# A change to a kernel

A Trainium2 kernel in raw Bass. Each change is traced through the code before it is run; then its result is given, and at the end why.

## The inputs

From the reference program:

~~~python
D_MODEL = 1024
BATCH = 1
SEQ = 512
DEPTH = 2
N_MIXERS = 3
BLOCK = 128
ROPE_THETA = 500000.0
ROPE_FRAC = 4
EPS = 1e-6
NEG_INF = -1e30
A_HEADS = 8
A_QK_DIM = 128
A_ROPE_DIM = A_QK_DIM // ROPE_FRAC
A_NOPE_DIM = A_QK_DIM - A_ROPE_DIM
A_V_DIM = 128
A_KV_RANK = 256
IDX_HEADS = 16
IDX_DIM = 64
TOPK_MAX = 256
B_HEADS = 16
B_KV_HEADS = 4
B_HEAD_DIM = 64
B_WINDOW = 128
C_HEADS = 8
C_HEAD_DIM = 128
C_BRANCHES = ((128, 1), (512, 4), (2048, 16))
MEM_LEN = 256
MEM_HEADS = 4
MEM_HEAD_DIM = 64
MEM_WIDTH = MEM_HEADS * MEM_HEAD_DIM
D_FF = 2816
CONV_WIDTH = 3
MIX_WIDTH = 1024
OUT_IN = MIX_WIDTH + MEM_WIDTH
A_SPLITS = (A_HEADS * A_QK_DIM, A_KV_RANK, A_ROPE_DIM, IDX_HEADS * IDX_DIM, IDX_DIM, IDX_HEADS, MEM_WIDTH)
B_SPLITS = (B_HEADS * B_HEAD_DIM, B_KV_HEADS * B_HEAD_DIM, B_KV_HEADS * B_HEAD_DIM, MEM_WIDTH)
C_SPLITS = (C_HEADS * C_HEAD_DIM, C_HEADS * C_HEAD_DIM, C_HEADS * C_HEAD_DIM, MEM_WIDTH)
N_A = len(range(0, DEPTH, N_MIXERS))
DEPTH_2 = 1
def setup_inputs(seed=0):
    out = dict(first_inputs(seed))
    for name, value in second_inputs(seed + 1).items():
        if name != "x":
            out[name + "_2"] = value
    return out
def setup_inputs(seed=0):
    import zlib
    import numpy as np
    out = dict(_drawn_inputs(seed))
    spreads = {}
    factors = {'g_mem': 8.0,
     'a_kv_norm': 8.0,
     'b_sinks': 22.042,
     'f_conv_b': 3.744,
     'b_mod_2': 3.682,
     'g_pre1_2': 3.705,
     'g_post1_2': 4.058,
     'g_pre2_2': 2.72,
     'g_post2_2': 4.01,
     'sink_2': 8.0,
     'conv_b_2': 25.784,
     'g_ffn': 3.285}
    for name, (base, spread) in spreads.items():
        noise = np.random.default_rng([zlib.crc32(name.encode()), seed]).standard_normal(out[name].shape)
        drawn = base * np.exp(spread * noise) if base else spread * noise
        out[name] = __import__('jax').numpy.asarray(drawn.astype(out[name].dtype))
    for name, factor in factors.items():
        out[name] = (out[name] * factor).astype(out[name].dtype)
    return out
~~~

## The kernel

This version passes the check below. Parts that the changes do not touch are left out, as marked.

~~~python
import math
from contextlib import ExitStack
import numpy as np
import concourse.bass as bass
from concourse import mybir
F32 = mybir.dt.float32
F32R = mybir.dt.float32r
I32 = mybir.dt.int32
ALU = mybir.AluOpType
ACT = mybir.ActivationFunctionType
AX = mybir.AxisListType
P = 128
S = 512
ROWT = S // P
D = 1024
DC = D // P
MEM = 256
# ... lines 18 to 26 left out
IDX_HEADS = 16
KV_RANK = 256
# ... lines 29 to 43 left out
def constants():
# ... lines 45 to 51 left out
    put("ident", np.eye(P, dtype=np.float32))
# ... lines 53 to 62 left out
    d = p % 64
    inv = np.float32(10000.0) ** (-(2.0 * (d % 16)).astype(np.float32) / np.float32(32))
    at = np.where((d < 32)[:, None], (s // 64)[None, :], (s % 64)[None, :]).astype(np.float32)
    ang = at * inv[:, None]
    sgn = np.where(d % 32 < 16, -1.0, 1.0)[:, None]
    axial = np.stack([np.cos(ang), np.sin(ang) * sgn], 1).astype(np.float32)
    i = np.arange(S)
    ang = 2 * np.pi * ((i[:, None] * i[None, :]) % S) / S
    rows = np.concatenate([np.cos(ang), -np.sin(ang)], 1) / math.sqrt(S * P)
# ... lines 72 to 78 stand in the diff
          ("b_in", 7, 2048, [2, 4, 2, 2, 2, 2, 2]), ("b_out", 8, 1280, 1),
          ("up10", HALF, 2048, 2), ("dn10", 8, HALF * P, 1), ("up11", HALF, 2048, 2), ("dn11", 8, HALF * P, 1),
          ("ctx", 1, 2048, 3),
          ("c_in", 13, 2048, [2, 2, 5] + [2] * 10),
          ("merge", 4, 2048, 4), ("c_out", 4, 2048, 2),
          ("up20", HALF, 2048, 2), ("dn20", 8, HALF * P, 1), ("up21", HALF, 2048, 2), ("dn21", 8, HALF * P, 1)]
def units(w, width):
    k, n = w.shape
    return w.reshape(k // P, P, n // width, width).transpose(2, 1, 0, 3).reshape(n // width, P, -1)
def lay_out(x):
# ... lines 89 to 92 left out
    q, ckv, kr, qi, ki, wi, qm = np.split(a, np.cumsum([1024, 256, 32, 1024, 64, 16]).tolist(), axis=1)
    misc = np.concatenate([kr, wi, np.zeros((D, 80), np.float32), ki, ki], 1)
    w["a_in"] = units(np.concatenate([ckv, misc, qi, q, qm], 1), 256)
    w["mod"] = x["w_mod_2"][0].T.reshape(24, 2, P, D).transpose(0, 2, 1, 3).reshape(24, P, 2 * D)
    uk = x["a_w_uk"][0]
    w["uk"] = units(np.concatenate([np.zeros((KV_RANK, 8, 32), np.float32), uk], 2).reshape(KV_RANK, 1024), 1024)
    w["uv"] = units(x["a_w_uv"][0].reshape(KV_RANK, 1024), 1024)
# ... lines 100 to 103 left out
    bq = b[:, :1024].reshape(D, 16, 64)[:, pair16].reshape(D, 1024)
    w["b_in"] = units(np.concatenate([b[:, 1024:1536], bq, b[:, 1536:]], 1), 256)
    bo = x["b_w_out"][0]
    w["b_out"] = units(np.concatenate([bo[:1024].reshape(16, 64, D)[pair16].reshape(1024, D), bo[1024:]]), P)
    ups = [x["f_w_up"][0], x["f_w_up"][1], x["w_up_2"][0]]
    downs = [x["f_w_down"][0], x["f_w_down"][1], x["w_down_2"][0]]
    for l in range(3):
        up = ups[l].reshape(DC, P, 2, FC, P).transpose(3, 1, 0, 2, 4).reshape(FC, P, 2048)
# ... lines 112 to 138 left out
class Phase:
# ... lines 140 to 142 left out
        self.split = split
        self.done = None
        self.free = None
    def before(self, u):
        return sum(self.tiles[:u]) if isinstance(self.tiles, list) else u * self.tiles
# ... lines 148 to 150 left out
class Chain:
    def __init__(self, eng, sem):
        self.eng, self.sem, self.n, self.off = eng, sem, 0, 0
    def step(self, ins):
        ins.then_inc(self.sem, 1)
        self.n += 1
        self.eng.wait_ge(self.sem, self.off + self.n)
# ... lines 158 to 177 left out
def program(nc, wdram, params_d, const_d, axial_d, rows_d, x_d, mem_d, ctx_d, cond_d, pos_d, out_d):
    ctx = ExitStack()
    with ctx:
        def sem(name):
            return ctx.enter_context(nc.semaphore(name))
# ... lines 183 to 185 left out
        XT = at("xT", 0, [DC, S])
        HH, HL = at("h_hi", 16, [10, S], F32R), at("h_lo", 36, [10, S], F32R)
        RAW = [at(f"raw{i}", 56 + 8 * i, [2048]) for i in range(2)]
        HI = [at(f"w_hi{i}", 72 + 8 * i, [2048], F32R) for i in range(2)]
        LO = [at(f"w_lo{i}", 88 + 8 * i, [2048], F32R) for i in range(2)]
        R = 104
        MEMT = at("memT", R, [DC, MEM])
        MEMH, MEML = at("mem_hi", R + 16, [DC, MEM], F32R), at("mem_lo", R + 24, [DC, MEM], F32R)
        AQ = at("a_q", R, [8, S])
        AQI, AK = at("a_q_idx", R + 16, [8, S]), at("a_k", R + 16, [8, S])
        CKV, KIDX, KROPE = at("c_kv", R + 32, [2, S]), at("k_idx", R + 36, [S]), at("k_rope", R + 38, [S])
        AV = at("a_v", R + 32, [ROWT, 1024])
        PICK = at("picked", R + 48, [3, S])
        CH, CL = at("c_hi", R + 56, [2, S], F32R), at("c_lo", R + 60, [2, S], F32R)
        WIDX = at("w_idx", R + 54, [ROWT, IDX_HEADS])
        QM = at("q_mem", R + 184 - 104 + 10, [2, S])
        GH, GL = at("g_hi", R, [HALF, S], F32R), at("g_lo", R + 22, [HALF, S], F32R)
        MODW, COND = [at(f"mod_w{i}", R + 44 + 8 * i, [2, D]) for i in range(2)], at("conditions", R + 60, [2, D])
# ... lines 204 to 207 left out
        GA, GF = at("gate_a", R, [8, S]), at("gate_f", R + 16, [8, S])
        CQ, FT = at("c_q", R + 32, [4, S]), at("f_t", R + 40, [4, S])
# ... lines 210 to 217 left out
        DFT = at("dft_rows", R + 64, [ROWT, 1024])
        T = at("work", R + 80, [7, S])
        TW = at("work_flat", R + 80, [7 * S])
# ... lines 221 to 233 left out
        ps = ctx.enter_context(nc.psum_tensor("psum", [P, 8 * S], F32))
        def bank(b, a=0, z=S):
            return ps[:, b * S + a:b * S + z]
        def par(name, k, n=1):
            return PRM[:, PCOL[name] + k:PCOL[name] + k + n]
        def cst(name, n=1, off=0):
            return CST[:, CCOL[name] + off:CCOL[name] + off + n]
        PH, land, split = {}, 0, 0
        for name, n, size, tiles in STREAM:
            ph = PH[name] = Phase(name, n, size, tiles, land, split)
            ph.done, ph.free = sem(f"{name}_done"), sem(f"{name}_read")
# ... lines 245 to 248 left out
        raw_landed = [sem("raw_landed0"), sem("raw_landed1")]
        hi_ready, lo_ready = sem("w_hi_ready"), sem("w_lo_ready")
        NORMS = {}
        nb = sc = 0
        for i, (name, nch, rows, splits) in enumerate([
                ("mem", 8, MEM, True), ("mix0", 8, S, True), ("ckv", 2, S, True), ("ffn0", 8, S, True),
                ("mix1", 8, S, True), ("ffn1", 8, S, True), ("final", 8, S, False), ("ctx", 8, MEM, True),
                ("pre1", 8, S, True), ("post1", 8, S, False), ("pre2", 8, S, True), ("post2", 8, S, False)]):
# ... lines 257 to 259 left out
        square_ready, square_used, root_ready = sem("square_ready"), sem("square_used"), sem("root_ready")
        scaled_ready, h_hi_ready, h_ready = sem("scaled_ready"), sem("h_hi_ready"), sem("h_ready")
        x_ready = sem("x_ready")
# ... lines 263 to 285 left out
        a_range = add_steps(
            [dict(nh=1, nk=(t + 1) * P, mask=cst("le", P) if t == 0 else PICK[:, t - 1, 0:(t + 1) * P],
                  scale=128 ** -0.5, sink=None,
# ... lines 289 to 302 left out
        def c_step(c, j, t):
            rows = slice(64 * j, 64 * j + 64)
# ... lines 305 to 307 left out
            kx = [CKX[rows, b * P:(b + 1) * P] for b in range(2)]
# ... lines 309 to 311 left out
            elif t == ROWT - 1:
# ... lines 313 to 316 left out
            return dict(nh=1, nk=n * P, mask=cst(mask, n * P), scale=0.125, sink=par("sink_c", 2 * c + j, 1),
                        qk=[(b * P, q, ks[b]) for b in range(n)], pv=[vs], out=[(64 * j, 64, t)])
        c_range = add_steps([c_step(c, j, t) for c in range(4) for j in range(2) for t in range(ROWT)],
                            2 * ROWT, [whole(c, CO) for c in range(4)])
# ... lines 321 to 323 left out
        def wide(s):
            return 640 if s >= c_range[0] else S
# ... lines 326 to 332 left out
        scores_done, max_ready, exp_done, p_ready = sem("scores_done"), sem("max_ready"), sem("exp_done"), sem("p_ready")
        turned_done, turned_ready, pv_done = sem("turned_done"), sem("turned_ready"), sem("pv_done")
        o_hi_ready, o_ready = sem("o_hi_ready"), sem("o_ready")
        def flushed(rng):
            return steps[rng[1] - 1]["flush"] + 1
        load_const, load_x, load_mem = sem("load_const"), sem("load_x"), sem("load_mem")
        load_ctx, load_tab = sem("load_ctx"), sem("load_tables")
        ones_ready, tables_ready = sem("ones_ready"), sem("tables_ready")
# ... lines 341 to 346 stand in the diff
        f1_done, f1_ready, f2_done, f2_hi, four_ready = (sem(n) for n in (
            "f1_done", "f1_ready", "f2_done", "f2_hi_ready", "four_ready"))
        gates_ready = sem("gates_ready")
        m_ready, m_hi, m_lo = sem("m_ready"), sem("m_hi_ready"), sem("m_lo_ready")
        vec_steps, act_steps = sem("vector_steps"), sem("scalar_steps")
        out_landed = sem("out_landed")
        block = ctx.enter_context(nc.Block())
        @block.sync
        def _(sp):
# ... lines 356 to 359 left out
            for ph in order:
                def load(i, j, ph=ph):
                    slot = (ph.land + j) % 2
                    if isinstance(i, int) and i == 0:
                        occupant_read(ph.land + j)
                    else:
                        sp.wait_ge(lo_ready, 2 * i + (j - 1 + ph.split))
                    u = 2 * i + j
                    src = wdram[ph.name][u] if isinstance(u, int) else \
                        wdram[ph.name][bass.ds(u, 1), :, :].rearrange("a p n -> p (a n)")
                    sp.dma_start(RAW[slot][:, 0:ph.size], src).then_inc(raw_landed[slot], 16)
                each_unit(sp, ph.n, load)
            for c in range(DC):
                sp.wait_ge(x_ready, XR["post2"] + c + 1)
                sp.dma_start(out_d[:, c, :], XT[:, c, :]).then_inc(out_landed, 16)
            sp.wait_ge(out_landed, 16 * DC)
        @block.gpsimd
        def _(pool):
            pool.memset(ONES[:], 1.0).then_inc(ones_ready, 1)
            for ph in order:
                def low(i, j, ph=ph):
                    slot = (ph.split + j) % 2
                    pool.wait_ge(hi_ready, 2 * i + (j + ph.split + 1))
                    nc.gpsimd.tensor_tensor(LO[slot][:, 0:ph.size], RAW[slot][:, 0:ph.size],
                                            HI[slot][:, 0:ph.size].bitcast(F32), ALU.subtract).then_inc(lo_ready, 1)
                each_unit(pool, ph.n, low)
        @block.scalar
        def _(act):
            chain = Chain(act, act_steps)
            def hi_unit(ph, i, j):
                slot = (ph.split + j) % 2
                act.wait_ge(raw_landed[slot], i * 16 + 16 * ((ph.land + j) // 2 + 1))
                if not isinstance(i, int) or i > 0:
                    act.wait_ge(ph.done, ph.before(2 * i + j - 1))
                elif ph.split + j >= 2:
                    g = ph.split + j - 2
                    q = max((q for q in order if q.split <= g), key=lambda q: q.split)
                    act.wait_ge(q.done, q.before(g - q.split + 1))
                nc.scalar.activation(HI[slot][:, 0:ph.size], RAW[slot][:, 0:ph.size], ACT.Copy).then_inc(hi_ready, 1)
            def next_hi(ph, i, j):
                if isinstance(i, int) and 2 * i + j == ph.n - 1:
                    k = order.index(ph) + 1
                    if ph.name != "a_in" and k < len(order):
                        hi_unit(order[k], 0, 0)
                elif j == 0:
                    hi_unit(ph, i, 1)
                else:
# ... lines 407 to 420 stand in the diff
                nc.scalar.activation(T[:, 2, 0:rows], bank(4, 0, rows), ACT.Sqrt, bias=cst("eps"),
                                     scale=1.0 / width).then_inc(root_ready, 1)
                if free is not None:
# ... lines 424 to 431 stand in the diff
            def attend(rng, between=None):
                lo, hi = rng
                def exps(s):
                    st, W = steps[s], steps[s]["nk"]
                    act.wait_ge(max_ready, s + 1)
                    if st["mask"] is None and s >= 3:
                        act.wait_ge(turned_done, s - 2)
                    for n in range(st["nh"]):
                        sm = TW[:, probs_at(s) + n * W:probs_at(s) + (n + 1) * W]
                        src = sm if st["mask"] is not None else ps[:, scores_at(s, n):scores_at(s, n) + W]
                        last = nc.scalar.activation(sm, src, ACT.Exp, bias=ST[:, s % 2, 2 + n:3 + n], scale=st["scale"],
# ... lines 443 to 447 left out
                def turned(s):
                    W = steps[s]["nk"] * steps[s]["nh"]
                    act.wait_ge(turned_done, s + 1)
# ... lines 451 to 453 left out
                    ins = nc.scalar.activation(TW[:, d:d + min(W, S)], bank(6, 0, min(W, S)), ACT.Copy)
                    if W > S:
                        a0 = scores_at(s, 1) + S - P
                        ins = nc.scalar.activation(TW[:, d + S:d + W], ps[:, a0:a0 + P], ACT.Copy)
                    ins.then_inc(turned_ready, 1)
                def flush(s):
# ... lines 460 to 462 left out
                    src = bank(7) if len(out.shape) == 2 else bank(7).rearrange("p (h n) -> p h n", h=4)
                    nc.scalar.activation(out, src, ACT.Copy).then_inc(o_hi_ready, 1)
# ... lines 465 to 476 left out
            def ffn_up(ph, first):
                def body(i, j):
                    next_hi(ph, i, j)
                    act.wait_ge(conv_ready, 2 * i + (j + 1 + first))
                    nc.scalar.activation(T[:, 2 + j, :], T[:, j, :], ACT.Silu).then_inc(silu_ready, 1)
                each_unit(act, ph.n, body)
            act.dma_start(MEMT[:], mem_d).then_inc(load_mem, 16)
            act.dma_start(CST[:], const_d).then_inc(load_const, 16)
# ... lines 485 to 521 stand in the diff
                W = (t + 1) * P
                for h in range(IDX_HEADS):
                    act.wait_ge(idx_done, n + 1)
                    if n >= 2:
                        act.wait_ge(idx_summed, n - 1)
                    nc.scalar.activation(T[:, n % 2, 0:W], bank(4 + n % 3, 0, W), ACT.Relu).then_inc(relu_ready, 1)
                    for tile in range(finished(FILL_IDX, n - 1) if n else 0, finished(FILL_IDX, n)):
                        if tile % 2:
                            hi_split(ph.split + 8 + tile // 2)
                    n += 1
            for c in range(2):
                act.wait_ge(ph.done, ph.before(10) + c + 1)
                nc.scalar.activation(QM[:, c, :], bank(c), ACT.Copy).then_inc(qkv_ready, 1)
            hi_split(ph.split + 12)
            uk, uv = PH["uk"], PH["uv"]
            for h in range(8):
                act.wait_ge(uk.done, h + 1)
                nc.scalar.activation(AK[:, h, :], bank(h % 4), ACT.Copy).then_inc(uk.free, 1)
                act.wait_ge(uk.free, h + 1)
                nc.scalar.activation(AK[0:32, h, :], KROPE[0:32, :], ACT.Copy).then_inc(qkv_ready, 1)
            act.wait_ge(qkv_ready, 11)
            for n in range(8):
                act.wait_ge(uv.done, n + 1)
                nc.scalar.activation(AV[:, n // 2, (n % 2) * S:(n % 2 + 1) * S], bank(n % 4), ACT.Copy).then_inc(uv.free, 1)
# ... lines 546 to 575 left out
            for u in range(3):
                next_hi(ph, u // 2, u % 2)
                if u == 1:
                    for t in range(ROWT):
                        act.wait_ge(ph.done, ph.before(1) + t + 1)
                        nc.scalar.activation(BV[:, t, :], bank(4 + t, 0, 256), ACT.Copy).then_inc(qkv_ready, 1)
            hi_split(ph.split + 4)
            def b_between(k):
                for tile in range(min(finished(FILL_B, k - 1) if k else 0, 8), min(finished(FILL_B, k), 8)):
                    if tile >= 6:
                        act.wait_ge(ph.done, ph.before(6) + tile - 5)
                        nc.scalar.activation(QM[:, tile - 6, :], bank(tile - 6), ACT.Copy).then_inc(qkv_ready, 1)
                    if tile % 2 and tile < 6:
                        hi_split(ph.split + 5 + tile // 2)
            attend(b_all, b_between)
            stream_only(PH["b_out"])
            norm("ffn1", lambda k: XT[:, k, :], lambda k: [(PH["b_out"].free, k + 1)], free=[(PH["b_out"].done, 8)])
            ffn(1, 22)
            act.wait_ge(o_ready, flushed(bm_range))
            act.dma_start(AXC[:], axial_d[:, 0, :]).then_inc(load_tab, 16)
            act.dma_start(AXS[:], axial_d[:, 1, :]).then_inc(load_tab, 16)
            act.wait_ge(PH["dn11"].done, 8)
            act.dma_start(CTXT[:], ctx_d).then_inc(load_ctx, 16)
            norm("final", lambda k: XT[:, k, :], lambda k: [(PH["dn11"].free, k + 1)])
            norm("ctx", lambda k: CTXT[:, k, :], lambda k: [(load_ctx, 16), (x_ready, 8)], free=[])
            ph = PH["ctx"]
            next_hi(ph, 0, 0)
            act.wait_ge(ph.done, 1)
            nc.scalar.activation(CKX[:], bank(0, 0, MEM), ACT.Copy).then_inc(ph.free, 1)
            for t in range(2):
                act.wait_ge(ph.done, t + 2)
                nc.scalar.activation(CVX[:, t, :], bank(1 + t, 0, P), ACT.Copy).then_inc(ph.free, 1)
            norm("pre1", lambda k: XT[:, k, :], lambda k: [(x_ready, XR["final"] + k + 1)], free=[(ph.done, 3)])
            ph = PH["c_in"]
            for u in range(3):
                next_hi(ph, u // 2, u % 2)
                if u == 2:
                    for t in range(ROWT):
                        act.wait_ge(ph.done, ph.before(2) + t + 2)
# ... lines 615 to 620 stand in the diff
                    if tile < 4:
                        dst = FT[:, tile, :]
                    else:
                        dst = (GA if tile < 12 else GF)[:, (tile - 4) % 8, :]
                    nc.scalar.activation(dst, bank(tile % 2), ACT.Copy).then_inc(ph.free, 1)
                    if tile % 2 and tile // 2 < 9:
# ... lines 627 to 637 stand in the diff
                    if g >= 2:
                        act.wait_ge(f2_done, g - 1)
                    nc.scalar.activation(F1[g % 2][:, 2 * t2:2 * t2 + 2, :],
# ... lines 641 to 646 stand in the diff
                for c in range(2):
                    m = 2 * u + c
                    act.wait_ge(m_ready, m + 1)
                    nc.scalar.activation(MH[:, m, :], T[:, 4 + m % 2, :], ACT.Copy).then_inc(m_hi, 1)
            stream_only(PH["c_out"])
            norm("post1", lambda k: Y[:, k, :], lambda k: [(PH["c_out"].free, k + 1)])
            norm("pre2", lambda k: XT[:, k, :], lambda k: [(x_ready, XR["post1"] + k + 1)], free=[(PH["c_out"].done, 8)])
            ffn(2, 44)
            norm("post2", lambda k: Y2[:, k, :], lambda k: [(PH["dn21"].free, k + 1)])
        @block.vector
        def _(v):
            chain = Chain(v, vec_steps)
            step = chain.step
            def norm(name, src, gain, shift=None, dst=(HH, HL), into=None):
                i, nch, rows, b, s = NORMS[name]
                v.wait_ge(root_ready, i + 1)
                step(nc.vector.reciprocal(T[:, 3, 0:rows], T[:, 2, 0:rows]))
                def low(k):
                    v.wait_ge(h_hi_ready, s + k + 1)
                    nc.vector.tensor_tensor(dst[1][:, k, 0:rows], T[:, 4 + k % 2, 0:rows],
                                            dst[0][:, k, 0:rows].bitcast(F32), ALU.subtract).then_inc(h_ready, 1)
                for k in range(nch):
                    if into is not None:
                        out = src(k) if into == "self" else T[:, 4 + k % 2, 0:rows]
                        ins = nc.vector.scalar_tensor_tensor(out=out, in0=src(k), scalar=gain(k), in1=T[:, 3, 0:rows],
                                                             op0=ALU.mult, op1=ALU.mult)
                        if into == "self":
                            ins.then_inc(x_ready, 1)
                        else:
                            step(ins)
                            nc.vector.tensor_tensor(XT[:, k, :], XT[:, k, :], out, ALU.add).then_inc(x_ready, 1)
                        continue
                    t = T[:, 4 + k % 2, 0:rows]
                    if k >= 2:
                        v.wait_ge(h_ready, s + k - 1)
                    ins = nc.vector.scalar_tensor_tensor(out=t, in0=src(k), scalar=gain(k), in1=T[:, 3, 0:rows],
                                                         op0=ALU.mult, op1=ALU.mult)
                    if shift is not None:
                        step(ins)
                        ins = nc.vector.tensor_scalar(t, t, shift(k), None, ALU.add)
                    ins.then_inc(scaled_ready, 1)
                    if k >= 1:
                        low(k - 1)
                if into is None:
                    low(nch - 1)
            ropes = []
            def rope(src, dst, cos, sin, half, done, count, n=P, swapped=None):
# ... lines 694 to 703 left out
                nc.vector.tensor_tensor(dst, dst, sw, ALU.add).then_inc(done, 1)
            def attend(rng, between=None):
                lo, hi = rng
                def maxes(s):
# ... lines 708 to 711 left out
                    if s >= 3:
                        v.wait_ge(turned_done, s - 2)
                    o = ST[:, s % 2, :]
                    for n in range(st["nh"]):
                        src = ps[:, scores_at(s, n):scores_at(s, n) + W]
                        if st["mask"] is None:
                            ins = nc.vector.tensor_reduce(o[:, n:n + 1], src, AX.X, ALU.max)
                        else:
                            ins = nc.vector.tensor_tensor_reduce(
# ... lines 721 to 724 left out
                    if st["sink"] is None:
                        nc.vector.tensor_scalar(o[:, 2:2 + nh], o[:, 0:nh], -st["scale"], None, ALU.mult).then_inc(max_ready, 1)
                    else:
                        step(nc.vector.scalar_tensor_tensor(out=o[:, 8:8 + nh], in0=o[:, 0:nh], scalar=st["scale"],
                                                            in1=st["sink"], op0=ALU.mult, op1=ALU.max))
                        nc.vector.tensor_scalar(o[:, 2:2 + nh], o[:, 8:8 + nh], -1.0, None, ALU.mult).then_inc(max_ready, 1)
                def probs(s):
# ... lines 732 to 737 left out
                    for n in range(nh):
                        sm = TW[:, probs_at(s) + n * W:probs_at(s) + (n + 1) * W]
                        ins = nc.vector.tensor_scalar(sm, sm, o[:, 10 + n:11 + n], None, ALU.mult)
                    ins.then_inc(p_ready, 1)
                def flush(s):
# ... lines 743 to 745 left out
                    src = bank(7) if len(out.shape) == 2 else bank(7).rearrange("p (h n) -> p h n", h=4)
                    nc.vector.tensor_tensor(out, src, hi_part.bitcast(F32), ALU.subtract).then_inc(o_ready, 1)
# ... lines 748 to 759 left out
            def mod_unit(u):
# ... lines 761 to 763 left out
                for c in range(2):
                    for w in range(2 if u < 8 else 1):
                        ins = nc.vector.tensor_tensor_reduce(TW[:, 4 * S:4 * S + D], MODW[u % 2][:, c, :], COND[:, w, :],
                                                             1.0, 0.0, ALU.mult, ALU.add, MODV[:, 2 * u + c, w:w + 1])
                        if c == 1 and (w == 1 or u >= 8):
                            ins.then_inc(mod_used, 1)
# ... lines 770 to 787 left out
            def ffn_up(ph, l, h, first, before):
# ... lines 789 to 792 left out
                def body(i, j):
# ... lines 794 to 805 left out
                    for k, sft in rest:
                        o, s_ = (slice(sft, S), slice(0, S - sft)) if sft > 0 else (slice(0, S + sft), slice(-sft, S))
                        ins = nc.vector.scalar_tensor_tensor(out=t[:, o], in0=a[:, s_], scalar=w(k), in1=t[:, o],
                                                             op0=ALU.mult, op1=ALU.add)
                        if k == rest[-1][0]:
                            ins.then_inc(conv_ready, 1)
# ... lines 812 to 816 left out
                    nc.vector.tensor_tensor(g, b, T[:, 2 + j, :], ALU.mult).then_inc(ph.free, 1)
# ... lines 818 to 821 left out
            def ffn(l, dst, modes):
                for h in range(2):
                    before = [(PH[f"dn{l}0"].done, 8)] if h else []
                    ffn_up(PH[f"up{l}{h}"], l, h, (2 * l + h) * HALF, before)
                    residual(PH[f"dn{l}{h}"], dst, modes[h])
            norm("mem", lambda k: MEMT[:, k, :], lambda k: par("g_mem", k), dst=(MEMH, MEML))
            norm("mix0", lambda k: XT[:, k, :], lambda k: par("g_mix", k))
# ... lines 829 to 834 left out
            v.wait_ge(h_ready, 16)
            step(nc.vector.tensor_copy(T[:, 0, :], POS[:]))
            for n, (name, quarter) in enumerate((("32", True), ("32", False), ("16", True), ("16", False))):
                ang, turns, red = T[:, 1, :], T[:, 2, :], T[:, 3 + n, :]
                step(nc.vector.tensor_scalar(ang, T[:, 0, :], cst("inv" + name), None, ALU.mult))
# ... lines 840 to 842 left out
                for k, c in enumerate((C1, C2, C3)):
                    step(nc.vector.scalar_tensor_tensor(out=red if k else red, in0=turns, scalar=-c, in1=red if k else ang,
                                                        op0=ALU.mult, op1=ALU.add))
                if quarter:
                    step(nc.vector.tensor_scalar(red, red, math.pi / 2, None, ALU.add))
                nc.vector.tensor_scalar(red, red, PI, -PI, ALU.min, ALU.max).then_inc(angle_ready, 1)
            v.wait_ge(tables_ready, 4)
            for k, (tab, name) in enumerate(((S32, "32"), (S16, "16"))):
                nc.vector.tensor_scalar(tab[:], tab[:], cst("sgn" + name), None, ALU.mult).then_inc(tables_ready, 1)
            v.wait_ge(tables_ready, 6)
# ... lines 853 to 870 stand in the diff
                step(nc.vector.tensor_copy(acc[:, t * P:(t + 1) * P], cst("le", P)))
            def pick_eight(t, last):
                acc = PICK[:, t - 1, 0:(t + 1) * P]
                step(nc.vector.max(M8[:], acc))
                step(nc.vector.match_replace(acc, M8[:], acc, PICKED))
                if last:
                    step(nc.vector.tensor_scalar(acc, acc, PICKED / 2, NEG, ALU.is_gt, ALU.mult))
            def q_rope(tile):
                u, c = 6 + tile // 2, tile % 2
                v.wait_ge(ph.done, ph.before(u) + c + 1)
                rope(bank((u % 2) * 2 + c), AQ[:, tile, :], C32, S32, 16, ph.free, 2 * u + c + 1)
            v.wait_ge(qkv_ready, 1)
            n = 0
            for t in range(1, ROWT):
                W = (t + 1) * P
                acc = PICK[:, t - 1, 0:W]
                for h in range(IDX_HEADS):
                    v.wait_ge(relu_ready, n + 1)
                    nc.vector.scalar_tensor_tensor(out=acc, in0=T[:, n % 2, 0:W], scalar=WIDX[:, t, h:h + 1], in1=acc,
# ... lines 890 to 896 left out
            for h in range(TOPK // 8):
                pick_eight(ROWT - 1, h == TOPK // 8 - 1)
            attend(a_all)
            def derive():
              step(nc.vector.tensor_tensor(MODV[:, :, 0], MODV[:, :, 0], par("b_mod", 0, 48), ALU.add))
              step(nc.vector.tensor_tensor(MODV[:, 0:16, 1], MODV[:, 0:16, 1], par("b_mod", 0, 16), ALU.add))
              for n, (g, col, w, one) in enumerate((("g_pre1", 8, 0, 1), ("g_pre1", 8, 1, 1), ("g_post1", 16, 0, 0),
# ... lines 904 to 911 left out
            def b_tile(u, c, dst, count):
                v.wait_ge(ph.done, ph.before(u) + c + 1)
# ... lines 914 to 930 left out
            v.wait_ge(load_tab, 32)
            for u in range(2):
                q_unit(u, CQ, 2 * u, AXC, AXS, 16)
            v.wait_ge(ph.done, ph.before(2) + 1)
# ... lines 935 to 941 left out
            for u in range(4):
                for c in range(2):
                    m = 2 * u + c
                    v.wait_ge(gates_ready, 2)
# ... lines 946 to 950 left out
                    nc.vector.tensor_tensor(t, T[:, c, :], T[:, 2 + c, :], ALU.add).then_inc(m_ready, 1)
# ... lines 952 to 963 left out
        def _(pe):
# ... lines 965 to 968 left out
            def products(out, pairs, done=None):
                n = len(pairs)
                for k, (wh, wl, ah, al, swap, ready) in enumerate(pairs):
                    if ready is not None:
                        pe.wait_ge(*ready)
                    for m, (w, a) in enumerate(((wh, ah), (wh, al), (wl, ah))):
                        l, r = (a, w) if swap else (w, a)
                        ins = nc.tensor.matmul(out, l, r, start=(k == 0 and m == 0), stop=(k == n - 1 and m == 2))
                        if k == n - 1 and m == 2 and done is not None:
                            ins.then_inc(done, 1)
                        yield
            def advance(work, count=None):
                while count is None or count > 0:
                    if next(work, True):
                        return
                    count = count and count - 1
            def side_by_side(tiles, kc, act_of, ready, done):
                for _, _, b in tiles:
                    bank_free(b)
                for k in range(kc):
                    pe.wait_ge(*ready(k))
                    ah, al = act_of(k)
                    for out, weights, _ in tiles:
                        wh, wl = weights(k)
                        for m, (w, a) in enumerate(((wh, ah), (wh, al), (wl, ah))):
                            ins = nc.tensor.matmul(out, w, a, start=(k == 0 and m == 0), stop=(k == kc - 1 and m == 2))
                            if k == kc - 1 and m == 2:
                                ins.then_inc(done, 1)
                            yield
            def gemm(ph, kc, width, act_hi, act_lo, rows=S, ready=None, first8=None):
                t = ph.tiles
                period = 2 * t
                def body(i, j):
                    u = 2 * i + j
                    slot = (ph.split + j) % 2
                    pe.wait_ge(lo_ready, 2 * i + (j + ph.split + 1))
# ... lines 1005 to 1029 left out
            def t_tiles(ph, u, cs, bs, width=256, rows=S, ah=HH, al=HL, kc=DC, ready=None):
                slot = (ph.split + u) % 2
# ... lines 1032 to 1043 left out
            def r_tiles(ph, u, rts, bs, lo, n, width=256, kc=DC, ah=HH, al=HL):
                slot = (ph.split + u) % 2
# ... lines 1046 to 1051 left out
            def unit_ready(ph, u):
                pe.wait_ge(lo_ready, ph.split + u + 1)
            def norm(name):
                i, nch, rows, b, s = NORMS[name]
                bank_free(4)
                for k in range(nch):
                    pe.wait_ge(square_ready, b + k + 1)
                    nc.tensor.matmul(bank(4, 0, rows), ONES[:], T[:, k % 2, 0:rows], start=(k == 0),
                                     stop=(k == nch - 1)).then_inc(square_used, 1)
                last_read[4] = (root_ready, i + 1)
# ... lines 1062 to 1064 left out
            def attend(rng, between=None):
                lo, hi = rng
                def scores(s):
# ... lines 1068 to 1075 left out
                    for off, q, k in st["qk"]:
                        n = k.shape[-1]
                        ins = nc.tensor.matmul(ps[:, scores_at(s, 0) + off:scores_at(s, 0) + off + n], q, k,
                                               start=True, stop=True)
                    ins.then_inc(scores_done, 1)
                def turn(s):
# ... lines 1082 to 1087 left out
                    for n in range(st["nk"] * st["nh"] // P):
                        a0 = 6 * S + n * P if n < 4 else scores_at(s, 1) + S - P
                        ins = nc.tensor.transpose(ps[:, a0:a0 + P], TW[:, probs_at(s) + n * P:probs_at(s) + (n + 1) * P],
                                                  cst("ident", P))
                    ins.then_inc(turned_done, 1)
                def values(s):
# ... lines 1094 to 1102 left out
                    for n in range(st["nh"]):
                        p0, m, col = st["out"][n]
                        for b in range(kb_n):
                            c0 = turned_at(s) + (n * kb_n + b) * P
                            ins = nc.tensor.matmul(ps[p0:p0 + m, 7 * S + col * P:7 * S + (col + 1) * P],
                                                   st["pv"][n][b], TW[:, c0:c0 + P], start=(b == 0), stop=(b == kb_n - 1))
                    ins.then_inc(pv_done, 1)
# ... lines 1110 to 1127 left out
            norm("mem")
            norm("mix0")
            ph = PH["memkv"]
            for u in range(4):
# ... lines 1132 to 1135 left out
                if u % 2 == 0:
                    advance(t_tiles(ph, u, (0, 1), (b, b + 1), rows=MEM, ah=MEMH, al=MEML,
                                    ready=h_chunk("mem") if u == 0 else None))
                else:
                    advance(r_tiles(ph, u, (0, 1), (b, b + 1), 0, 256, ah=MEMH, al=MEML))
            for b in range(4):
                last_read[b] = (ph.free, 5 + b)
            ph = PH["a_in"]
            for u in range(6):
                unit_ready(ph, u)
                b = (u % 2) * 2
# ... lines 1147 to 1162 stand in the diff
                    b = (u % 2) * 2
                    yield from t_tiles(ph, u, (0, 1), (b, b + 1))
                    last_read[b], last_read[b + 1] = (ph.free, 2 * u + 1), (ph.free, 2 * u + 2)
            rest = a_rest()
            n = 0
            pe.wait_ge(ph.free, 12)
            for t in range(1, ROWT):
                for h in range(IDX_HEADS):
                    b = 4 + n % 3
# ... lines 1172 to 1178 left out
                    advance(rest, FILL_IDX)
                    n += 1
            advance(rest)
            for b in (4, 5, 6):
                last_read[b] = (relu_ready, n)
            last_read[0], last_read[1] = (qkv_ready, 2), (qkv_ready, 3)
            ph = PH["uk"]
            unit_ready(ph, 0)
            pe.wait_ge(h_ready, NORMS["ckv"][4] + 2)
            for h in range(8):
                if h >= 4:
                    last_read[h % 4] = (ph.free, h - 3)
                advance(t_tiles(ph, 0, (h,), (h % 4,), width=1024, ah=CH, al=CL, kc=2))
# ... lines 1192 to 1230 left out
            def b_between(k, first):
                if first:
# ... lines 1233 to 1235 left out
                    elif k % 4 == 2 and group == 8:
                        pe.wait_ge(qkv_ready, 17)
                else:
                    advance(rest, FILL_B)
            pe.wait_ge(qkv_ready, 15)
# ... lines 1241 to 1275 left out
            pe.wait_ge(qkv_ready, 21)
# ... lines 1277 to 1279 left out
            pe.wait_ge(load_tab, 48)
            for g in range(4):
                for t2 in range(2):
# ... lines 1283 to 1287 left out
                    for t in range(2):
                        rt = 2 * t2 + t
                        ins = nc.tensor.matmul(bank(t2, t * 256, t * 256 + 256), FT[:, g, rt * P:(rt + 1) * P],
                                               cst("dft_c", 256), start=True, stop=True)
                    ins.then_inc(f1_done, 1)
# ... lines 1293 to 1295 left out
                for n in range(8):
                    rt, part = n // 2, n % 2
                    ins = nc.tensor.matmul(bank(2 + g % 2), F1[g % 2][:, rt, part * P:(part + 1) * P],
                                           DFT[:, rt, part * S:(part + 1) * S], start=(n == 0), stop=(n == 7))
                ins.then_inc(f2_done, 1)
            last_read.update({0: (f1_ready, 7), 1: (f1_ready, 8), 2: (four_ready, 3), 3: (four_ready, 4)})
            ph = PH["merge"]
            pe.wait_ge(o_ready, flushed(c_range))
            pe.wait_ge(four_ready, 4)
            for u in range(4):
                unit_ready(ph, u)
                slot = (ph.split + u) % 2
# ... lines 1308 to 1323 left out
def kernel(**inputs):
# ... lines 1325 to 1329 left out
    const, axial, rows = constants()
# ... lines 1331 to 1344 left out
~~~

## The check

Each version is built for the chip and then run in the instruction-level simulator with its race detector on. The run must end, and the outputs must be finite and agree with the reference within bounds. A version can fail by a data race, a semaphore race, a deadlock, NaN or inf, wrong values, a read of memory that it has not written, or a refusal by the build. The simulator fills memory that was never written with NaN and refuses most reads of bytes that still belong to an earlier tile. The race detector takes semaphore waits and drains, with what follows from them, as order. Queue order serves between TensorE's matmuls and transposes, except in the row-tile case below; on another engine it does not order a compute instruction's write after an earlier compute instruction's read, whatever the distance. It also counts as data races, when nothing orders them, two engines on one PSUM bank and 32-partition quadrant, reads included; two matmuls from different row tiles of one tiling mode into one bank and quadrant; and two Pool instructions in which different Q7 cores both read or both write the same 16 partitions, the cores being counted from each operand's start partition. A wait on an engine's compute instruction covers its earlier compute instructions. Most reads of SBUF or PSUM bytes last written under another tensor's name are refused, padding included.

## Change 1, to the kernel above

~~~diff
--- before.py
+++ after.py
@@ -72,7 +72,7 @@
     rows = rows.astype(np.float32).reshape(ROWT, P, 2 * S).transpose(1, 0, 2)
     return c, axial, np.ascontiguousarray(rows)
 STREAM = [("memkv", 4, 2048, [2, 2, 2, 2]),
-          ("a_in", 11, 2048, [2, 3, 2, 2, 2, 2, 2, 2, 2, 2, 2]),
+          ("a_in", 11, 2048, 2),
           ("uk", 1, 2048, 8), ("uv", 1, 2048, 8),
           ("a_out", 8, 1280, 1),
           ("up00", HALF, 2048, 2), ("dn00", 8, HALF * P, 1), ("up01", HALF, 2048, 2), ("dn01", 8, HALF * P, 1),
@@ -341,6 +341,7 @@
         angle_ready = sem("angle_ready")
         load_cond, cond_ready = sem("load_cond"), sem("cond_ready")
         mod_landed, mod_used = [sem("mod_landed0"), sem("mod_landed1")], sem("mod_used")
+        misc_ready, misc_turned = sem("misc_ready"), sem("misc_turned")
         idx_done, relu_ready, idx_summed = sem("idx_done"), sem("relu_ready"), sem("idx_summed")
         conv_ready, silu_ready, g_ready = sem("conv_ready"), sem("silu_ready"), sem("g_ready")
         qkv_ready = sem("qkv_ready")
@@ -407,14 +408,12 @@
                     hi_unit(ph, i + 1, 0)
             def stream_only(ph):
                 each_unit(act, ph.n, lambda i, j: next_hi(ph, i, j))
-            def norm(name, src, ready, free=None, dst=(HH, HL), width=D, root_free=()):
+            def norm(name, src, ready, free=None, dst=(HH, HL), width=D, root_free=(), halfway=None, parts="squares root"):
                 i, nch, rows, b, s = NORMS[name]
-                for k in range(nch):
-                    for w in ready(k):
-                        act.wait_ge(*w)
-                    if k >= 2:
-                        act.wait_ge(square_used, b + k - 1)
-                    nc.scalar.activation(T[:, k % 2, 0:rows], src(k), ACT.Square).then_inc(square_ready, 1)
+                if "squares" in parts:
+                    squares(nch, rows, b, src, ready)
+                if "root" not in parts:
+                    return
                 for w in root_free:
                     act.wait_ge(*w)
                 act.wait_ge(square_used, b + nch)
@@ -424,8 +423,17 @@
                     for w in free:
                         act.wait_ge(*w)
                     for k in range(nch):
+                        if halfway and k == 4:
+                            halfway()
                         act.wait_ge(scaled_ready, s + k + 1)
                         nc.scalar.activation(dst[0][:, k, 0:rows], T[:, 4 + k % 2, 0:rows], ACT.Copy).then_inc(h_hi_ready, 1)
+            def squares(nch, rows, b, src, ready):
+                for k in range(nch):
+                    for w in ready(k):
+                        act.wait_ge(*w)
+                    if k >= 2:
+                        act.wait_ge(square_used, b + k - 1)
+                    nc.scalar.activation(T[:, k % 2, 0:rows], src(k), ACT.Square).then_inc(square_ready, 1)
             def hi_split(g):
                 q = max((q for q in order if q.split <= g), key=lambda q: q.split)
                 hi_unit(q, (g - q.split) // 2, (g - q.split) % 2)
@@ -485,37 +493,46 @@
             act.dma_start(PRM[:], params_d).then_inc(load_const, 16)
             act.dma_start(POS[:], pos_d.partition_broadcast(P)).then_inc(load_const, 16)
             act.dma_start(XT[:], x_d).then_inc(load_x, 16)
-            norm("mem", lambda k: MEMT[:, k, :], lambda k: [(load_mem, 16), (load_const, 48)], free=[], dst=(MEMH, MEML))
+            norm("mem", lambda k: MEMT[:, k, :], lambda k: [(load_mem, 16)], free=[], dst=(MEMH, MEML),
+                 root_free=[(load_const, 48)])
             ph = PH["memkv"]
             hi_unit(ph, 0, 0)
             hi_unit(ph, 0, 1)
-            norm("mix0", lambda k: XT[:, k, :], lambda k: [(load_x, 16)], free=[])
-            for u in range(4):
+            def mem_copies(u):
                 l, v = u // 2, u % 2
-                if u:
-                    hi_split(u + 1)
                 for c in range(2):
                     act.wait_ge(ph.done, 2 * u + c + 1)
                     b = (u % 2) * 2 + c
                     dst = MV[l][:, c, :] if v else MK[l][:, c, :]
                     nc.scalar.activation(dst, bank(b, 0, 256), ACT.Copy).then_inc(ph.free, 1)
+            def first_mem_unit():
+                mem_copies(0)
+                hi_split(2)
+            norm("mix0", lambda k: XT[:, k, :], lambda k: [(load_x, 16)], free=[], halfway=first_mem_unit)
+            for u in range(1, 4):
+                hi_split(u + 2)
+                mem_copies(u)
             for n, dst in enumerate((C32, S32, C16, S16)):
                 act.wait_ge(angle_ready, n + 1)
                 nc.scalar.activation(dst[:], T[:, 3 + n, :], ACT.Sin).then_inc(tables_ready, 1)
             ph = PH["a_in"]
-            for u in range(6):
-                next_hi(ph, u // 2, u % 2)
-                if u == 0:
-                    for c in range(2):
-                        act.wait_ge(ph.done, c + 1)
-                        nc.scalar.activation(CKV[:, c, :], bank(c), ACT.Copy).then_inc(ph.free, 1)
-                if u == 1:
-                    act.wait_ge(ph.done, ph.before(1) + 3)
-                    nc.scalar.activation(WIDX[:], bank(5, 0, 64).rearrange("p (t h) -> p t h", h=16), ACT.Copy,
-                                         scale=1.0 / 32).then_inc(qkv_ready, 1)
-                if u == 2:
-                    norm("ckv", lambda k: CKV[:, k, :], lambda k: [(ph.free, 2), (tables_ready, 6)], free=[], dst=(CH, CL),
-                         width=KV_RANK, root_free=[(ph.free, 8)])
+            for c in range(2):
+                act.wait_ge(ph.done, c + 1)
+                nc.scalar.activation(CKV[:, c, :], bank(c), ACT.Copy).then_inc(ph.free, 1)
+            act.wait_ge(tables_ready, 6)
+            ckv_norm = dict(src=lambda k: CKV[:, k, :], ready=lambda k: [(ph.free, 2)], free=[], dst=(CH, CL),
+                            width=KV_RANK, root_free=[(ph.free, 4)])
+            norm("ckv", parts="squares", **ckv_norm)
+            hi_split(ph.split + 2)
+            act.wait_ge(ph.done, 3)
+            nc.scalar.activation(PICK[:, 0, :], bank(2), ACT.Copy).then_inc(misc_ready, 1)
+            hi_split(ph.split + 3)
+            norm("ckv", parts="root", **ckv_norm)
+            act.wait_ge(misc_turned, 1)
+            nc.scalar.activation(WIDX[:], bank(5).rearrange("p (t h) -> p t h", h=P)[:, :, 32:48], ACT.Copy,
+                                 scale=1.0 / 32).then_inc(qkv_ready, 1)
+            for u in range(4, 7):
+                hi_split(ph.split + u)
             hi_split(ph.split + 7)
             n = 0
             for t in range(1, ROWT):
@@ -615,6 +632,7 @@
                         nc.scalar.activation(CV[:, t, :], bank(4 + t, 0, P), ACT.Copy).then_inc(qkv_ready, 1)
             hi_split(ph.split + 4)
             act.wait_ge(ph.free, 5)
+            act.dma_start(DFT[:], rows_d).then_inc(load_tab, 16)
             def c_between(k):
                 for tile in range(finished(FILL_C, k - 1) if k else 0, finished(FILL_C, k)):
                     act.wait_ge(ph.done, ph.before(3) + tile + 1)
@@ -627,11 +645,7 @@
                         hi_split(ph.split + 5 + tile // 2)
             attend(c_range, c_between)
             c_between(32)
-            act.wait_ge(turned_done, c_range[1])
-            act.dma_start(DFT[:], rows_d).then_inc(load_tab, 16)
             act.wait_ge(ph.free, ph.total - 4)
-            for n, gate in enumerate((GA, GF)):
-                nc.scalar.activation(gate[:], gate[:], ACT.Sigmoid).then_inc(gates_ready, 1)
             for g in range(4):
                 for t2 in range(2):
                     act.wait_ge(f1_done, 2 * g + t2 + 1)
@@ -641,6 +655,9 @@
                                          bank(t2).rearrange("p (t n) -> p t n", t=2), ACT.Copy).then_inc(f1_ready, 1)
                 act.wait_ge(f2_done, g + 1)
                 nc.scalar.activation(HH[:, 4 + g, :], bank(2 + g % 2), ACT.Copy).then_inc(f2_hi, 1)
+                if g in (1, 2):
+                    gate = (GA, GF)[g - 1]
+                    nc.scalar.activation(gate[:], gate[:], ACT.Sigmoid).then_inc(gates_ready, 1)
             ph = PH["merge"]
             for u in range(4):
                 next_hi(ph, u // 2, u % 2)
@@ -853,18 +870,20 @@
             ph = PH["a_in"]
             v.wait_ge(ph.free, 2)
             v.wait_ge(ph.done, ph.before(1) + 1)
+            v.wait_ge(misc_ready, 1)
             rope(bank(2)[0:32, :], KROPE[0:32, :], C32, S32, 16, ph.free, 3, 32)
             v.wait_ge(ph.done, ph.before(1) + 2)
             rope(bank(3), KIDX[:], C16, S16, 8, ph.free, 4)
             v.wait_ge(ph.free, 4)
+            norm("ckv", lambda k: CKV[:, k, :], lambda k: par("kv_norm", k), dst=(CH, CL))
+            v.wait_ge(h_ready, NORMS["ckv"][4] + 2)
             def q_unit(u, dst, n, cos, sin, half):
                 for c in range(2):
                     v.wait_ge(ph.done, ph.before(u) + c + 1)
                     rope(bank((u % 2) * 2 + c), dst[:, n + c, :], cos, sin, half, ph.free, 2 * u + c + 1)
             for u in range(2, 6):
                 q_unit(u, AQI, 2 * (u - 2), C16, S16, 8)
-                if u == 3:
-                    norm("ckv", lambda k: CKV[:, k, :], lambda k: par("kv_norm", k), dst=(CH, CL))
+            v.wait_ge(qkv_ready, 1)
             for t in range(1, ROWT):
                 acc = PICK[:, t - 1, :]
                 step(nc.vector.memset(acc[:, 0:t * P], 0.0))
@@ -1147,16 +1166,14 @@
                 advance(t_tiles(ph, u, (0, 1), (b, b + 1), ready=h_chunk("mix0") if u == 0 else None))
                 last_read[b], last_read[b + 1] = (ph.free, 2 * u + 1), (ph.free, 2 * u + 2)
                 if u == 1:
-                    slot = (ph.split + u) % 2
+                    norm("ckv")
+                    pe.wait_ge(misc_ready, 1)
                     bank_free(5)
                     for rt in range(ROWT):
-                        advance(products(bank(5, rt * 16, rt * 16 + 16), [
-                            (HI[slot][:, k * 256 + 32:k * 256 + 48], LO[slot][:, k * 256 + 32:k * 256 + 48],
-                             HH[:, k, rt * P:(rt + 1) * P], HL[:, k, rt * P:(rt + 1) * P], True, None)
-                            for k in range(DC)], ph.done if rt == ROWT - 1 else None))
+                        ins = nc.tensor.transpose(bank(5, rt * P, (rt + 1) * P), PICK[:, 0, rt * P:(rt + 1) * P],
+                                                  cst("ident", P))
+                    ins.then_inc(misc_turned, 1)
                     last_read[5] = (qkv_ready, 1)
-                if u == 3:
-                    norm("ckv")
             def a_rest():
                 for u in range(6, 11):
                     unit_ready(ph, u)
~~~

### Trace

1. Hunks in order.
- STREAM: `a_in` goes from a tile list totalling 23 to 2 per unit, total 22.
- New semaphores `misc_ready`, `misc_turned`.
- Scalar `norm` is split into `squares` and root, with a `halfway` hook at k == 4.
- The mem norm moves `(load_const, 48)` to `root_free`.
- The first memory copies move inside mix0. Splits run one group earlier.
- The `a_in` head is rewritten: misc tile to `PICK[:, 0, :]`, PE transposes into bank 5, WIDX copied from columns 32:48.
- The DFT load moves ahead of C attention and loses `turned_done`.
- Sigmoids move to g = 1 and 2.
- Vector: `misc_ready` wait, ckv norm before the q ropes, `qkv_ready` 1 before the memsets.
- PE: ckv norm at u == 1, four transposes replacing the products.

2. Counts. `before(u)` is now 2u. WIDX used a third done on unit 1, which is gone; `act.wait_ge(ph.done, 3)` is misc tile c = 0. `before(10) + c + 1` is 21 and 22, matching 11 units of two. A unit 2 split waits `before(1)` = 2, unit 3 waits 4, unit 7 waits 12. For uk, g is a_in's unit 9 and the wait is `before(10)` = 20. These agree.

3. Are all groups split once and in order? Groups 0 and 1 are split before mix0, `hi_split(2)` in the hook, then u = 1, 2, 3 give 3, 4, 5 (a_in units 0 and 1, its split being 4). Next come +2, +3, the loop 4 to 6, and +7. The index loop starts at +8. Nothing is missing or doubled.

4. Can the hook deadlock? Scalar stops before mix0's hi 4 on memkv.done 1 and 2. PE finishes `norm("mix0")` on squares alone, which scalar issued before the root. Then it runs memkv unit 0 on MEMH/MEML with `h_chunk("mem")`; vector has finished mem before mix0. Vector stalls in `low(4)` but nothing PE needs is behind that. `hi_split(2)` waits done 2, already met. At u = 1, `hi_split(3)` waits done 4: unit 1 goes to banks 2 and 3, which need no copy first. At u = 2, group 4 waits done 6: unit 2 needs banks 0 and 1, freed by the hook. At u = 3, group 5 waits done 8: unit 3 needs banks 2 and 3, freed by `mem_copies(1)`. No cycle.

5. Does the mem norm read CST too early? The squares read only MEMT, and the wait `(load_mem, 16)` remains. The root reads `cst("eps")` after `root_free` waits 48. Vector reads PRM after `root_ready`, so the order carries. Closed.

6. The a_in head, engine by engine. Scalar: CKV copies (free 2), tables 6, ckv squares, split +2, copy of bank 2, split +3 (done 4), root. PE: units 0 and 1, `norm("ckv")` on the squares, wait `misc_ready`, transposes, then unit 2. Vector: free 2, done 3, `misc_ready`, rope to free 3, rope to free 4, ckv norm. Root waits free 4 and `square_used`; both arrive without the root. Vector's norm then waits `root_ready`. Scalar's hi feeds `low`; then scalar waits `misc_turned`, which PE has posted. PE unit 4 needs free 5 and 6 from ropes after the ckv norm. That ends.

7. Does the misc layout deliver the weights? `misc` is kr 0:32, wi 32:48, zeros to 128, then ki twice. Tile 0 puts wi on partitions 32:48 of bank 2. Transposing block rt gives positions on partitions and misc columns at rt*128; `[:, :, 32:48]` with h = P yields [128, 4, 16], the shape of WIDX. Zeros fill the remaining rows, so no unwritten value is transposed. The four blocks fill exactly the 2 KiB bank. They are not accumulating, so clearing bits harms nothing.

8. Bank conflicts on 2 and 5: the Trainium skill's PSUM page says reads by two engines collide as well. Scalar reads bank 2 and posts `misc_ready`; vector waits for it before its rope. PE rewrites bank 2 at unit 3 only after free 3, which follows. Bank 5: `misc_turned` orders scalar after PE, and `(qkv_ready, 1)` orders PE's later index use.

9. Is PICK reused too soon? It is written by scalar, read by the transposes, then memset by vector. The added `v.wait_ge(qkv_ready, 1)` follows `misc_turned`, so the PE reads are done. The identity is in CST; PE reaches it through `misc_ready`, posted by scalar after load_const 48. Name and writer match.

10. Work rows. Old `root_free` was free 8 because ropes of units 2 and 3 ran before the root; now vector runs only ropes 3 and 4 before it, so 4 suffices. Could a later rope overwrite T rows still read for ckv? `v.wait_ge(h_ready, NORMS["ckv"][4] + 2)` follows the lows, each after scalar's hi, so T[:, 2] to T[:, 5] are free. T[:, 0] and T[:, 1] are read by PE before `square_used`, waited on before the root. The rope body is left out.

11. Gates. GA and GF are complete at `act.wait_ge(ph.free, ph.total - 4)`, still ahead of the loop, so in-place sigmoid reads finished copies. Scalar posts 1 after g = 1 and 2 after g = 2; vector's merge waits 2. Scalar's Fourier loop has no printed wait on merge, so no cycle appears.

12. DFT occupies R+64 to R+80. The old wait for all turns is gone; only `act.wait_ge(ph.free, 5)` precedes the DMA. Does anything live there in C attention? Printed neighbours are clear: CQ R+32..40, FT R+40..48, T/TW from R+80, QM R+90. AXC and AXS, if there, have been read by the five ropes counted by free 5. The placements of CK, CV, CKX, CVX and CO are left out. The old wait would not have covered the last step's value product, so CV was not protected by it; a key tensor could have been. This cannot be settled from printed lines.

13. Semaphore `load_tab`: DFT's increment now comes after free 5, which vector posts after its wait for 32, so 32 is met only by AXC and AXS. PE's wait for 48 still needs all three. F1 writes follow `f1_done`, behind PE's attention work, so the lost `turned_done` wait opens nothing there.

14. Weighing: every traced chain closes. The riskiest new access is the early DFT DMA, closed as far as printed by `act.wait_ge(ph.free, 5)`; if a C key lies beneath it, a data race would come first. The likelier forecast is a pass.

Verdict before the run: it passes the check (chance of passing: 75 in 100).

### Result

The version passed the check.

## Why change 1 passed

A near version failed with a data race:

~~~text
PsumBankConflict: PSUM bank conflict (core 0): Activation READ(psum) and the earlier DVE READ(psum) both use PSUM bank 2, partitions 0-31, and nothing orders them: the earlier instruction is DVE instruction #72 and engine Activation is only synchronized with DVE instructions through #71.
Prior Instruction I-3648 : DVE StreamShuffle wait:S[a_in_done]>=3 out=[dt.float32@work_106_set+1024:[[3584, 32], [1, 512]]] in=[dt.float32@psum_set+1024:[[4096, 32], [1, 512]]] mask=(16, 17, 18, 19, 20, 21, 22, 23, 24, 25, 26, 27, 28, 29, 30, 31, 0, 1, 2, 3, 4, 5, 6, 7, 8, 9, 10, 11, 12, 13, 14, 15)  update:S[vector_steps]++1
[cut]
~~~

From that version to this one:

~~~diff
--- before.py
+++ after.py
@@ -871,4 +871,5 @@
             v.wait_ge(ph.free, 2)
             v.wait_ge(ph.done, ph.before(1) + 1)
+            v.wait_ge(misc_ready, 1)
             rope(bank(2)[0:32, :], KROPE[0:32, :], C32, S32, 16, ph.free, 3, 32)
             v.wait_ge(ph.done, ph.before(1) + 2)
~~~

The easiest place to break is PSUM bank 2, which holds the misc tile. The change gives it a second reader: Activation's `nc.scalar.activation(PICK[:, 0, :], bank(2), ACT.Copy)`, beside the vector engine's `rope(bank(2)[0:32, :], ...)`. Both wait for the same matmul, Activation with `act.wait_ge(ph.done, 3)` and the vector engine with `before(1) + 1` = 3, so that count does not order them with each other.

The line that does is `v.wait_ge(misc_ready, 1)`: Activation's copy posts `misc_ready` on completion, and only then does the rope read.

The near version lacks exactly that line. Its message names the rope's StreamShuffle, waiting only on `a_in_done` >= 3, against an Activation read of bank 2, partitions 0-31; Activation is synchronized with DVE only through #71, and the shuffle is #72.

The deciding rule is in the check's statement, the message and the skill's PSUM page alike: two engines may not be unordered on one bank and quadrant, even when both only read. The page reports that such reads collide on the chip too; no run here shows that (not run). In the kernel before the change the printed head has no Activation read of bank 2 at this point.

The trace in hindsight. The forecast was right. Step 8 decided it: two engines reading bank 2 collide, and `misc_ready` puts the vector engine's rope after Activation's copy, which is the pair the near version's message names. Step 14 ranked the DFT load as riskiest; the near version instead shows the bank 2 pair, already closed in step 8. Step 10 left the rope body open and step 12 the placements of CK, CV, CKX, CVX and CO, both because of left-out lines; step 12's count of five ropes by `free` 5 also leans on left-out lines. The pass settles for this simulated run that neither doubt is a reported race.

To carry over. When a change adds a second engine's read of a PSUM bank, check that one reader waits on the other's completion: a shared wait on the producing matmul does not order two readers, and two reads of one bank and quadrant already conflict.
